# A change to a kernel

A Trainium2 kernel in Tile for eight cores. Each change is traced through the code before it is run; then its result is given, and at the end why.

## The inputs

From the reference program:

~~~python
D_MODEL = 1024
BATCH = 1
SEQ = 256
DEPTH = 2
HEAD_DIM = 64
A_HEADS = 4
A_WIDTH = A_HEADS * HEAD_DIM
B_WIDTH = 256
SHORT_CONV = 3
C_WIDTH = 256
CONF_CONV = 31
D_Q_HEADS = 8
D_KV_HEADS = 2
D_GROUP = D_Q_HEADS // D_KV_HEADS
D_WIDTH = D_Q_HEADS * HEAD_DIM
D_KV_WIDTH = D_KV_HEADS * HEAD_DIM
WINDOW = 128
Q_BLOCK = 128
N_BRANCH = 4
REL_BUCKETS = 32
REL_MAX_DIST = 128
PLE_DIM = 256
D_FF = 2816
EPS = 1e-6
NEG_INF = -1e30
A_QKV_END = 3 * A_WIDTH
A_F_END = A_QKV_END + A_HEADS
B_END = A_F_END + 3 * B_WIDTH
C_END = B_END + 2 * C_WIDTH
D_END = C_END + D_WIDTH + 2 * D_KV_WIDTH
N_IN = D_END + N_BRANCH * D_MODEL
kernel_name = 'hybrid_gated_parallel_mixer'
_drawn_inputs = setup_float32
def setup_float32(seed: int = 0) -> dict:
    key = jax.random.key(0)
    ks = iter(jax.random.split(key, 48))
    def nrm(shape, scale):
        return scale * jax.random.normal(next(ks), shape, jnp.float32)
    def gain(shape):
        return 1.0 + nrm(shape, 0.05)
    D, F = D_MODEL, D_FF
    return {
        'x': nrm((BATCH, SEQ, D), 1.0),
        'p': nrm((DEPTH, BATCH, SEQ, PLE_DIM), 1.0),
        'ffn1_norm_pre': gain((DEPTH, D)),
        'ffn1_w_gu': nrm((DEPTH, D, 2 * F), D ** -0.5),
        'ffn1_w_down': nrm((DEPTH, F, D), F ** -0.5),
        'ffn1_norm_post': gain((DEPTH, D)),
        'mix_norm_pre': gain((DEPTH, D)),
        'w_in': nrm((DEPTH, D, N_IN), D ** -0.5),
        'b_forget': 3.0 + nrm((DEPTH, A_HEADS), 1.0),
        'b_gate': nrm((DEPTH, N_BRANCH * D), 0.1),
        'conv_short': nrm((DEPTH, SHORT_CONV, B_WIDTH), SHORT_CONV ** -0.5),
        'conv_dw': nrm((DEPTH, CONF_CONV, C_WIDTH), CONF_CONV ** -0.5),
        'conv_dw_bias': nrm((DEPTH, C_WIDTH), 0.02),
        'conv_ln_gain': gain((DEPTH, C_WIDTH)),
        'conv_ln_bias': nrm((DEPTH, C_WIDTH), 0.02),
        'attn_sinks': nrm((DEPTH, D_Q_HEADS), 0.5),
        'rel_bias': nrm((REL_BUCKETS, D_Q_HEADS), 0.5),
        'w_br_a': nrm((DEPTH, A_WIDTH, D), A_WIDTH ** -0.5),
        'w_br_b': nrm((DEPTH, B_WIDTH, D), B_WIDTH ** -0.5),
        'w_br_c': nrm((DEPTH, C_WIDTH, D), C_WIDTH ** -0.5),
        'w_br_d': nrm((DEPTH, D_WIDTH, D), D_WIDTH ** -0.5),
        'w_o': nrm((DEPTH, D, D), D ** -0.5),
        'mix_norm_post': gain((DEPTH, D)),
        'ffn2_norm_pre': gain((DEPTH, D)),
        'ffn2_w_gu': nrm((DEPTH, D, 2 * F), D ** -0.5),
        'ffn2_w_down': nrm((DEPTH, F, D), F ** -0.5),
        'ffn2_norm_post': gain((DEPTH, D)),
        'ple_norm_gate': gain((DEPTH, D)),
        'w_ple_gate': nrm((DEPTH, D, D), D ** -0.5),
        'w_ple': nrm((DEPTH, PLE_DIM, D), PLE_DIM ** -0.5),
        'ple_norm_post': gain((DEPTH, D)),
    }
def setup_float32(seed=0):
    import zlib
    import numpy as np
    out = dict(_drawn_inputs(seed))
    spreads = {}
    factors = {'conv_dw_bias': 2.863, 'conv_ln_bias': 6.015, 'attn_sinks': 8.0, 'ple_norm_gate': 6.13}
    for name, (base, spread) in spreads.items():
        noise = np.random.default_rng([zlib.crc32(name.encode()), seed]).standard_normal(out[name].shape)
        drawn = base * np.exp(spread * noise) if base else spread * noise
        out[name] = __import__('jax').numpy.asarray(drawn.astype(out[name].dtype))
    for name, factor in factors.items():
        out[name] = (out[name] * factor).astype(out[name].dtype)
    return out
def setup_inputs():
    return {k: jnp.asarray(v).astype(jnp.bfloat16) for k, v in setup_float32(0).items()}
~~~

## The kernel

This version passes the check below. Parts that the changes do not touch are left out, as marked.

~~~python
import math
import numpy as np
import ml_dtypes
import concourse.bass as bass
from concourse import mybir
BF = mybir.dt.bfloat16
F32 = mybir.dt.float32
I32 = mybir.dt.int32
ALU = mybir.AluOpType
AF = mybir.ActivationFunctionType
AX = mybir.AxisListType
ALL = ("core_a", "core_b", "hbm")
D = 1024
FL = 352
A_F = 768
B0 = 772
C0 = B0 + 768
D0 = C0 + 512
G0 = D0 + 768
EPS = 1e-6
NEG = -1e30
WINDOW = (2.6, 1.6)
SHARE = 0.65
DUTY = 0.6
EXL = (2.1, 1.5)
SPD = 1.0
HOP = 0.15
PR = dict(rn0=-3, rn1=-4, h1=1, gates=0, c=1, a=1, d=0, v=2, b=3, uc=-1, qk=0, fin=-1, down=-1, el=0, proj=-1,
          ple=-3, pp=5, pr=3, lag=0.0, keep=0, gwait=0, stag=3.0)
QK1, QK2, T3, TV, GT, F1 = 0, 128, 256, 384, 512, 1024
WIN_N = 1025
# ... lines 32 to 38 left out
        "w_br_c": (None, None, ALL),
        "w_br_d": (None, None, ALL),
        "attn_sinks": (None, ALL),
        "rel_bias": (None, ALL),
        "conv_short": (None, None, ALL),
        "conv_dw": (None, None, ALL),
        "conv_dw_bias": (None, ALL),
    }
def _consts():
    ident = np.eye(128, dtype=np.float32)
    j = np.arange(128)[:, None]
    kk = np.arange(256)[None, :]
    tri = (j <= kk).astype(np.float32)
    q = np.arange(128)[:, None]
    k = np.arange(128)[None, :]
    mask = np.where(k <= q, 0.0, NEG).astype(np.float32)
    dm = np.tile(np.eye(32, dtype=np.float32), (4, 1))
    oh = np.zeros((128, 384), dtype=np.float32)
    for i in range(383):
        dist = 255 - i
        if 0 <= dist < 128:
            if dist < 16:
                b = dist
            else:
                val = np.float32(np.log(np.float32(dist) / np.float32(16.0))) / np.float32(math.log(128 / 16)) * np.float32(16)
                b = min(16 + int(val), 31)
            oh[b, i] = 1.0
        else:
            oh[32, i] = NEG
    oh[32, 383] = NEG
    cj = ident - np.float32(1.0 / 256)
    sel = np.zeros((128, 128), dtype=np.float32)
    for r in range(32):
        sel[r, (r // 2) * 8 + 6 + r % 2] = 1.0
    return np.concatenate([ident, tri, mask, dm, oh, cj, sel], axis=1).astype(ml_dtypes.bfloat16)
def kernel(tc, ins, outs):
    nc = tc.nc
    V, S, P, T, SP = nc.vector, nc.scalar, nc.gpsimd, nc.tensor, nc.sync
    GROUPS = [list(range(8))]
    out = outs[0]
    from contextlib import ExitStack
    ctx = ExitStack()
    cst = ctx.enter_context(tc.tile_pool(name="cst", bufs=1))
    wp = ctx.enter_context(tc.tile_pool(name="wp", bufs=1))
    ap2 = ctx.enter_context(tc.tile_pool(name="act", bufs=1))
    hp = ctx.enter_context(tc.tile_pool(name="hp", bufs=2))
    sm = ctx.enter_context(tc.tile_pool(name="sm", bufs=4))
    pb = ctx.enter_context(tc.tile_pool(name="pb", bufs=6, space=bass.MemoryType.PSUM))
    pr_ = ctx.enter_context(tc.tile_pool(name="pr", bufs=1, space=bass.MemoryType.PSUM))
    dr = ctx.enter_context(tc.tile_pool(name="dr", bufs=1, space=bass.MemoryType.DRAM))
    blk = tc.block(name="net", schedule_with_timeline_sim=True)
    blk.__enter__()
    pid = SP.partition_id()
    S.preload_act_table_set("natural_log_exp_and_others")
    xs = cst.tile([32, 1024], BF, name="xs")
    for h in range(2):
        SP.dma_start(out=xs[16 * h:16 * h + 16, :], in_=ins["x"][0, bass.ds(pid * 16 + 128 * h, 16), :])
    tab = nc.inline_tensor(_consts(), name="ktab")
    cid = cst.tile([128, 128], BF, name="cid")
    S.dma_start(out=cid[:], in_=tab[:, 0:128])
    grow0 = cst.tile([16, 128], BF, name="grow0")
    S.dma_start(out=grow0[:], in_=ins["ffn1_norm_pre"].rearrange("l (c p) -> (l c) p", p=128))
    ident = cid[:]
    cn = cst.tile([128, 1184], BF, name="cn")
    P.dma_start(out=cn[:, 128:1184], in_=tab[:, 128:1184])
    tri, cmask = cn[:, 128:384], cn[:, 384:512]
    dmask = cn[:, 512:544]
    cJ, selB = cn[:, 928:1056], cn[0:32, 1056:1184]
    wgu, wdn, win, wbr, wo, wpg, wpl = {}, {}, {}, {}, {}, {}, {}
    bulk = []
    clock, arrive = [3.2], {}
    def ld(out, in_, x=1.0):
        d = SP.dma_start(out=out, in_=in_)
        n = 2
        for v in out.shape:
            n *= v
        cost = n * x / 330e3
        acc = 0.0
        if len(bulk) >= 6:
            for prev, c in reversed(bulk):
                acc += c
                if acc >= WINDOW[1 if 0 in win else 0]:
                    tc.add_manual_dep(d.ins, prev.ins.name,
                                      mybir.DependencyInfo(mybir.DependencyClass.Sync, mybir.DependencyReason.DATA),
                                      reason="pace the weight stream")
                    break
        bulk.append((d, cost))
        clock[0] += cost / SHARE
    def load_gu(f, L):
        t = wp.tile([128, 8, 704], BF, name=f"wgu{f}{L}", tag="wgu", bufs=3)
        src = ins[f"ffn{f}_w_gu"][L].rearrange("(k p) n -> p k n", p=128)
        for o, c in ((0, 0), (352, 2816)):
            for q in range(2):
                ld(t[:, 4 * q:4 * q + 4, o:o + 352], src[:, 4 * q:4 * q + 4, bass.ds(pid * FL + c, FL)])
        wgu[f, L] = t
        arrive["gu", f, L] = clock[0]
    def load_dn(f, L):
        t = wp.tile([128, 3, 1024], BF, name=f"wdn{f}{L}", tag="wdn", bufs=3)
        src = ins[f"ffn{f}_w_down"][L]
        ld(t[:, 0, :], src[0:128, :])
        ld(t[:, 1, :], src[128:256, :])
        ld(t[0:96, 2, :], src[256:352, :])
        wdn[f, L] = t
        arrive["dn", f, L] = clock[0]
    def load_win(L):
        t = wp.tile([128, 8, WIN_N], BF, name=f"win{L}", tag="win")
        src = ins["w_in"][L].rearrange("(k p) n -> p k n", p=128)
        def lw(dst, n, off):
            ld(t[:, :, dst:dst + n], src[:, :, bass.ds(off, n)], 2.2)
        lw(T3, 32, pid * 32 + C0)
        lw(T3 + 32, 32, pid * 32 + (C0 + 256))
        lw(T3 + 64, 32, pid * 32 + (B0 + 256))
        lw(T3 + 96, 32, pid * 32 + (B0 + 512))
        lw(QK1, 64, pid * 64 + D0)
        lw(QK1 + 64, 64, (pid // 2) * 64)
        lw(QK2, 64, (pid // 4) * 64 + (D0 + 512))
        lw(QK2 + 64, 64, (pid // 2) * 64 + 256)
        lw(F1, 1, (pid // 2) + A_F)
        lw(TV + 32, 64, (pid // 4) * 64 + (D0 + 640))
        lw(TV + 96, 32, pid * 32 + 512)
        lw(TV, 32, pid * 32 + B0)
        for b in range(4):
            for q in range(2):
                ld(t[:, 4 * q:4 * q + 4, GT + 128 * b:GT + 128 * b + 128],
                   src[:, 4 * q:4 * q + 4, bass.ds(pid * 128 + (G0 + 1024 * b), 128)], 2.0)
        win[L] = t
        arrive["win", L] = clock[0]
    def load_mix(L):
        t = wp.tile([128, 10, 128], BF, name=f"wbr{L}")
        ld(t[:, 0:4, :], ins["w_br_d"][L].rearrange("(q b) n -> q b n", b=4))
        ld(t[:, 4:6, :], ins["w_br_a"][L].rearrange("(q b) n -> q b n", b=2))
        ld(t[:, 6:8, :], ins["w_br_b"][L].rearrange("(q b) n -> q b n", b=2))
        ld(t[:, 8:10, :], ins["w_br_c"][L].rearrange("(q b) n -> q b n", b=2))
        wbr[L] = t
        t = wp.tile([128, 1024], BF, name=f"wo{L}")
        ld(t[:], ins["w_o"][L])
        wo[L] = t
        arrive["wo", L] = clock[0]
    def load_pg(L):
        t = wp.tile([128, 8, 1024], BF, name=f"wpg{L}")
        src = ins["w_ple_gate"][L].rearrange("(k p) n -> p k n", p=128)
        for q in range(8):
            ld(t[:, q:q + 1, :], src[:, q:q + 1, :])
        wpg[L] = t
        arrive["pg", L] = clock[0]
    def load_pl(L):
        t = wp.tile([128, 2, 1024], BF, name=f"wpl{L}")
        src = ins["w_ple"][L].rearrange("(k p) n -> p k n", p=128)
        for q in range(2):
            ld(t[:, q:q + 1, :], src[:, q:q + 1, :])
        wpl[L] = t
        arrive["pl", L] = clock[0]
    PE_, ACT_, DVE_ = 0, 1, 2
    LAG = PR["lag"]
    class Order:
        def __init__(self, banks):
            self.free = [0.0, 0.0, 0.0]
            self.tasks, self.ev, self.seq = [], {}, 0
            self.banks = [0.0] * banks
            self.last = None
        def add(self, gen, t, prio, parent=None):
            task = dict(gen=gen, t=t, prio=prio, req=None, parent=parent, kids=0, seq=self.seq, val=None)
            task["root"] = parent["root"] if parent else task["seq"]
            self.seq += 1
            self.tasks.append(task)
            self.step(task)
        def step(self, task):
            while True:
                try:
                    req = task["gen"].send(task["val"])
                except StopIteration:
                    self.tasks.remove(task)
                    p = task["parent"]
                    if p is not None:
                        p["kids"] -= 1
                        p["t"] = max(p["t"], task["t"])
                        if p["kids"] == 0:
                            p["req"] = ("go",)
                    return
                task["val"] = None
                k = req[0]
                if k == "set":
                    self.ev[req[1]] = task["t"]
                elif k == "prio":
                    task["prio"] += req[1]
                elif k == "lat":
                    task["t"] += req[1]
                elif k == "fork":
                    task["req"] = ("join",)
                    task["kids"] = len(req[1])
                    for g in req[1]:
                        pr = task["prio"]
                        if isinstance(g, tuple):
                            g, pr = g[0], pr + g[1]
                        self.add(g, task["t"], pr, task)
                    return
                elif k == "give":
                    self.banks.append(task["t"])
                else:
                    task["req"] = req
                    return
        def start(self, task):
            r = task["req"]
            if r[0] == "join":
                return None
            if r[0] == "go":
                return task["t"]
            if r[0] == "wait":
                return max(task["t"], self.ev[r[1]]) if r[1] in self.ev else None
            if r[0] == "bank":
                return max(task["t"], sorted(self.banks)[r[1]]) if len(self.banks) > r[1] else None
            t = task["t"]
            if r[0] == PE_ and task.get("pe") == t:
                t -= HOP
            return max(t, self.free[r[0]])
        def warm(self, s0):
            gap = s0 - self.free[PE_]
            ok = [b for b in self.banks if b <= self.free[PE_]]
            n = int(gap * DUTY / 0.135)
            if n < 1 or not ok or self.free[PE_] < 5.0:
                return
            w = pb.tile([128, 512], F32, name="bank")
            for _ in range(n):
                T.matmul(w[:, 0:256], lhsT=ones[:], rhs=wz[:], start=True, stop=True)
            self.banks.remove(max(ok))
            self.banks.append(self.free[PE_] + 0.135 * n + HOP)
        def run(self):
            while self.tasks:
                best = None
                for task in self.tasks:
                    s0 = self.start(task)
                    if s0 is None:
                        continue
                    lag = LAG if task["req"][0] == PE_ and task["prio"] > 0 and self.last != task["root"] else 0.0
                    key = (max(s0, task["t"] + lag), task["prio"], task["t"], task["seq"])
                    if best is None or key < best[0]:
                        best = (key, task)
                assert best is not None, [(k["req"], k["seq"]) for k in self.tasks]
                (s0, _, _, _), task = best
                r = task["req"]
                task["t"] = s0
                if r[0] == "bank":
                    self.banks.remove(min(self.banks))
                    task["val"] = pb.tile([128, 512], F32, name="bank")
                elif r[0] not in ("go", "wait"):
                    if r[0] == PE_:
                        self.last = task["root"]
                        self.warm(s0)
                    self.free[r[0]] = s0 + r[1]
                    task["t"] = s0 + r[1] + HOP
                    task["pe"] = task["t"] if r[0] == PE_ else None
                self.step(task)
    def mm(n, cols=128):
        return (PE_, n * (cols / 1950.0 + 0.002) * SPD)
    def act(n=128, ps=0):
        return (ACT_, 0.10 + n / 1200.0 - 0.05 * ps)
    def dve(n=128):
        return (DVE_, 0.07 + n / 960.0)
    BANK, LBANK, GIVE = ("bank", 0), ("bank", PR["keep"]), ("give",)
    EX = EXL
    ones = cst.tile([128, 128], BF, name="ones")
    V.memset(ones[:], 1.0)
    onesD = cst.tile([128, 128], BF, name="onesD")
    V.memset(onesD[:], 1.0 / 256)
    nJ = cst.tile([128, 128], BF, name="nJ")
    V.memset(nJ[:], -1.0 / 256)
    wz = cst.tile([128, 256], BF, name="wz")
    V.memset(wz[:], 0.0)
    epsb = cst.tile([128, 1], F32, name="epsb")
    V.memset(epsb[:], EPS)
    gt = cst.tile([128, 8, 2, 8], F32, name="gt")
    g0 = cst.tile([128, 16], F32, name="g0")
    upad, sqpad = [], []
    for h in range(2):
        t = cst.tile([128, 8, 32], BF, name=f"upad{h}")
        V.memset(t[:], 0.0)
        upad.append(t)
        t = cst.tile([128, 8, 32], BF, name=f"sqpad{h}")
        V.memset(t[:], 0.0)
        sqpad.append(t)
    x4s, x3s, vps = [], [], {}
    for L in range(2):
        t = cst.tile([128, 288], BF, name=f"x4{L}")
        V.memset(t[:], 0.0)
        x4s.append(t)
        t = cst.tile([96, 264], BF, name=f"x3{L}")
        V.memset(t[:], 0.0)
        x3s.append(t)
        for h in range(2):
            t = cst.tile([128, 2, 128], BF, name=f"vp{L}{h}")
            V.memset(t[:], 0.0)
            vps[L, h] = t
    def gain(i, L):
        if i == 0:
            return g0[:, 8 * L:8 * L + 8].unsqueeze(2).broadcast_to([128, 8, 16])
        return gt[:, i, L, :].unsqueeze(2).broadcast_to([128, 8, 16])
    def bc(r, n=16):
        return r[:].unsqueeze(1).broadcast_to([128, 8, n])
    def ag(h, dst, src, pattern="R p f -> S p R f", sizes=None):
        with tc.collective(replica_groups=GROUPS, shared_outs=[dst], sems=1, stream=f"h{h}") as cc:
            (recv,) = cc.sems
            inc = cc.remote_dma_broadcast_einops(dst, src, remote_sem=recv, repeat=pattern, sizes=sizes)
            cc.wait_inc(recv, inc, acquire=[dst])
    def a2a(h, dst, src):
        with tc.collective(replica_groups=GROUPS, shared_outs=[dst], sems=1, stream=f"h{h}") as cc:
            (recv,) = cc.sems
            inc = cc.remote_dma_broadcast_einops(dst, src, remote_sem=recv, rearrange="R p S f -> S p R f")
            cc.wait_inc(recv, inc, acquire=[dst])
    hs = [None, None]
    def rstd(s, sq, o, n=16):
        yield mm(8, n)
        for c in range(8):
            T.matmul(s[:, o:o + n], lhsT=ones[:], rhs=sq[:, c, :], start=(c == 0), stop=(c == 7))
        l = sm.tile([128, n], F32, name=f"rs_l{n}", bufs=6)
        yield act(n, 1)
        S.activation(l[:], s[:, o:o + n], AF.Ln, scale=1.0 / D, bias=epsb[:])
        r = sm.tile([128, n], F32, name=f"rs_r{n}", bufs=6)
        yield act(n)
        S.activation(r[:], l[:], AF.Exp, scale=-0.5)
        return r
    def pre_norm(h, gi, L, s, o, dst):
        hv = hs[h]
        sq = ap2.tile([128, 8, 16], BF, name=f"sq{h}")
        hg = ap2.tile([128, 8, 16], F32, name=f"hg{h}")
        yield act()
        S.activation(sq[:], hv[:], AF.Square)
        yield dve()
        V.tensor_tensor(hg[:], hv[:], gain(gi, L), ALU.mult)
        r = yield from rstd(s, sq, o)
        yield dve()
        first[h] = V.tensor_tensor(dst, hg[:], bc(r), ALU.mult)
    def gather_u(h, gi, L, s, o):
        u = ap2.tile([128, 8, 16], BF, name=f"u{h}")
        yield from pre_norm(h, gi, L, s, o, u[:])
        U = ap2.tile([128, 8, 8, 16], BF, name=f"U{h}", tag=f"U{h}")
        ag(h, U[:].rearrange("p r c t -> p r (c t)"), u[:].rearrange("p c t -> p (c t)"))
        yield ("set", ("U", h))
        yield ("lat", EX[L])
        return U
    def reduce_post(h, sA, gi, L, f):
        rv = ap2.tile([128, 8, 128], BF, name=f"rv{h}", tag=f"rv{h}")
# ... lines 380 to 385 left out
        sq = ap2.tile([128, 8, 16], BF, name=f"sq{h}")
        yield act(128, 1)
        S.activation(sq[:], fv, AF.Square)
        fg = ap2.tile([128, 8, 16], F32, name=f"hg{h}")
# ... lines 390 to 392 left out
        t = ap2.tile([128, 8, 16], F32, name=f"pt{h}")
        yield dve()
        V.tensor_tensor(t[:], fg[:], bc(r), ALU.mult)
        hn = hp.tile([128, 8, 16], F32, name=f"h{h}")
# ... lines 397 to 399 left out
    def norm_gather(h, sA, g1, g2, L):
        yield ("prio", RN[h])
        yield from reduce_post(h, sA, g1, L, fb[h])
        U = yield from gather_u(h, g2, L, fb[h], 160)
        yield ("prio", -RN[h])
        return U
    def out_proj(h, lhs, rhs, nk, last=None, res=None):
        sA = ap2.tile([128, 8, 8, 16], BF, name=f"sA{h}", tag=f"sA{h}")
        if res is not None:
            res.append(sA)
        uid[0] += 1
        u = uid[0]
        bk = {}
        def mmul(c0, m, ks):
            for k in ks:
                T.matmul(bk[c0][:, 128 * (m - c0):128 * (m - c0) + 128], lhsT=lhs(m, k), rhs=rhs(k),
                         start=(k == 0), stop=(k == nk - 1))
        def pe():
            groups = ((0, 4), (4, 6), (6, 8))
            early = set()
            if last is not None:
                for c0, c1 in groups:
                    if c0 == 6:
                        bk[c0] = fb[h]
                    else:
                        bk[c0] = yield BANK
                    yield mm(nk - 1)
                    mmul(c0, c0, range(nk - 1))
                yield ("wait", last)
            for c0, c1 in groups:
                if last is None:
                    if c0 == 6:
                        bk[c0] = fb[h]
                    else:
                        bk[c0] = yield BANK
                for m in range(c0, c1):
                    ks = range(nk - 1, nk) if last is not None and m == c0 else range(nk)
                    yield mm(len(ks))
                    mmul(c0, m, ks)
                yield ("set", (u, c0))
        left = {0: 1, 4: 1, 6: 2}
        def evac(b, c0, c1, eng):
            yield ("wait", (u, b))
            src = bk[b][:, 128 * (c0 - b):128 * (c1 - b)].rearrange("p (c s t) -> p s c t", c=c1 - c0, s=8)
            yield act(128 * (c1 - c0)) if eng is S else dve(128 * (c1 - c0))
            (S.copy if eng is S else V.tensor_copy)(sA[:, :, c0:c1, :], src)
            left[b] -= 1
            if left[b] == 0 and b != 6:
                yield GIVE
# ... lines 449 to 451 left out
    RN = (PR["rn0"], PR["rn1"])
    def ffn(h, U, f, L):
        wg, wd = wgu[f, L], wdn[f, L]
        hid = ap2.tile([128, 3, 128], BF, name=f"hid{h}")
# ... lines 456 to 458 left out
        def pe():
            yield ("wait", ("gu", f, L))
            for o, ms in ((0, (0, 1)), (0, (2,)), (352, (0, 1)), (352, (2,))):
                if (o, ms[0]) == (0, 2):
                    b = fb[h]
                else:
                    b = yield BANK
                bk[o, ms[0]] = b
                for m in ms:
                    n = 128 if m < 2 else 96
                    c = 128 * (m - ms[0])
                    for k in range(8):
                        if k % 4 == 0:
                            yield mm(4)
                        T.matmul(b[0:n, c:c + 128], lhsT=wg[:, k, o + 128 * m:o + 128 * m + n],
                                 rhs=U[:, :, k, :], start=(k == 0), stop=(k == 7))
                yield ("set", (u, o, ms[0]))
        def el(m, w):
            n = 128 if m < 2 else 96
            e = ap2.tile([128, w], F32, name=f"fe{h}{m}")
            t = ap2.tile([128, w], F32, name=f"ft{h}{m}")
            yield ("wait", (u, 0, m))
            g = bk[0, m][0:n, 0:w]
            yield act(w, 1)
            S.activation(e[0:n, :], g, AF.Exp, scale=-1.0)
            yield act(w)
            S.activation(e[0:n, :], e[0:n, :], AF.Ln, bias=1.0)
            yield act(w)
            S.activation(e[0:n, :], e[0:n, :], AF.Exp, scale=-1.0)
            yield dve(w)
            V.tensor_tensor(t[0:n, :], e[0:n, :], g, ALU.mult)
            if m == 0:
                yield GIVE
            yield ("wait", (u, 352, m))
            yield dve(w)
            V.tensor_tensor(hid[0:n, :, :].rearrange("p m t -> p (m t)")[:, 128 * m:128 * m + w], t[0:n, :],
                            bk[352, m][0:n, 0:w], ALU.mult)
            yield GIVE
            yield ("set", (u, "hid", m))
        kk = (128, 128, 96)
        def down():
            yield ("wait", (u, "hid", 0))
            yield ("wait", ("dn", f, L))
            return (yield from out_proj(h, lambda m, k: wd[0:kk[k], k, 128 * m:128 * m + 128],
                                        lambda k: hid[0:kk[k], k, :], 3, (u, "hid", 2), res))
        res = []
        yield ("fork", [pe(), (el(0, 256), PR["el"]), (el(2, 128), PR["el"]), (down(), PR["down"])])
        return res[0]
    grow = cst.tile([128, 128], BF, name="grow")
    srow = cst.tile([32, 128], BF, name="srow")
    V.memset(srow[:], 0.0)
    lng = cst.tile([128, 2, 2, 2], BF, name="lng")
    r4 = cst.tile([1, 4], BF, name="r4")
    rel = cst.tile([33, 1], BF, name="rel")
    V.memset(rel[32:33, :], 1.0)
    ps_ = cst.tile([32, 2, 256], BF, name="ps_")
    oh = cst.tile([33, 384], BF, name="oh")
    def small_loads_sp():
        for L in range(2):
            SP.dma_start(out=srow[4 * L:4 * L + 4, :],
                         in_=ins["b_gate"][L, :].rearrange("(b n) -> b n", b=4)[:, bass.ds(pid * 128, 128)])
        SP.dma_start(out=r4[:, 2:4], in_=ins["b_forget"].rearrange("l h -> h l")[bass.ds(pid // 2, 1), :])
        for L in range(2):
            for h in range(2):
                SP.dma_start(out=ps_[16 * h:16 * h + 16, L, :], in_=ins["p"][L, 0, bass.ds(pid * 16 + 128 * h, 16), :])
    gnames = ["ffn1_norm_pre", "ffn1_norm_post", "mix_norm_pre", "mix_norm_post",
              "ffn2_norm_pre", "ffn2_norm_post", "ple_norm_gate", "ple_norm_post"]
    small = [(grow[16 * i:16 * i + 16, :], ins[gnames[i]].rearrange("l (c p) -> (l c) p", p=128)) for i in (1, 2)]
    for L in range(2):
        small.append((srow[8 + 8 * L:8 + 8 * L + 7, :].rearrange("g (j c) -> g j c", j=4),
                      ins["conv_dw"][L, 0:28, :].rearrange("(g j) c -> g j c", j=4)))
        small.append((srow[8 + 8 * L + 7:8 + 8 * L + 8, 0:96].rearrange("g (j c) -> g j c", j=3),
                      ins["conv_dw"][L, 28:31, :].rearrange("(g j) c -> g j c", j=3)))
    NPRE = len(small)
    small += [(grow[16 * i:16 * i + 16, :], ins[gnames[i]].rearrange("l (c p) -> (l c) p", p=128))
              for i in (0, 3, 4, 5, 6, 7)]
    for L in range(2):
        small.append((srow[24 + L:25 + L, 0:96].rearrange("g (j c) -> g j c", j=3), ins["conv_short"][L:L + 1, :, :]))
    small.append((srow[26:28, 0:32], ins["conv_dw_bias"][:, :]))
    small.append((r4[:, 0:2], ins["attn_sinks"].rearrange("l o -> o l")))
    small.append((lng[:, 0], ins["conv_ln_gain"].rearrange("l (q b) -> q l b", b=2)))
    small.append((lng[:, 1], ins["conv_ln_bias"].rearrange("l (q b) -> q l b", b=2)))
    def small_loads(a, b, after=None):
        for o, i in small[a:b]:
            d = P.dma_start(out=o, in_=i)
            if after is not None:
                tc.add_manual_dep(d.ins, after.ins.name,
                                  mybir.DependencyInfo(mybir.DependencyClass.Sync, mybir.DependencyReason.DATA),
                                  reason="behind the first exchange")
    st = cst.tile([128, 32], F32, name="st")
    cdw, csh, bm = [], [], []
    lnn = cst.tile([128, 2, 2, 2], F32, name="lnn")
    lnp = cst.tile([128, 2, 2, 2], F32, name="lnp")
    sc4 = cst.tile([128, 4], F32, name="sc4")
    pT = cst.tile([128, 2, 2, 32], BF, name="pT")
    pn = [None, None]
    def prep_gains():
        b = yield BANK
        yield mm(1)
        T.matmul(b[:, 0:128], lhsT=grow[:], rhs=ident, start=True, stop=True)
        gv = gt[:].rearrange("p n l c -> p n (l c)")
        ptv = b[:, 0:128].rearrange("p (n m) -> p n m", n=8)
        yield dve()
        V.tensor_copy(gv, ptv)
        for i in (1, 5):
            yield dve(16)
            V.tensor_scalar(gv[:, i:i + 1], ptv[:, i:i + 1], 0.5, None, ALU.mult)
        yield GIVE
    def prep_mix():
        b = yield BANK
        yield mm(1)
        T.matmul(b[:, 0:32], lhsT=srow[:], rhs=cid[0:32, 0:32], start=True, stop=True)
        yield dve(32)
        V.tensor_copy(st[:], b[:, 0:32])
        yield dve(8)
        V.tensor_scalar(st[:, 0:8], b[:, 0:8], -1.0, None, ALU.mult)
        yield mm(1)
        T.matmul(b[:, 32:36], lhsT=ones[0:1, :], rhs=r4[:], start=True, stop=True)
        yield dve(8)
        V.tensor_copy(sc4[:], b[:, 32:36])
        yield GIVE
        for L in range(2):
            t = cst.tile([128, 8, 32], BF, name=f"cdw{L}")
            yield dve(256)
            V.tensor_tensor(t[:], dmask.unsqueeze(1).broadcast_to([128, 8, 32]),
                            st[:, 8 + 8 * L:16 + 8 * L].unsqueeze(2).broadcast_to([128, 8, 32]), ALU.mult)
            cdw.append(t)
            t = cst.tile([96, 32], BF, name=f"csh{L}")
            yield dve(32)
            V.tensor_scalar(t[:], cn[0:96, 512:544], st[0:96, 24 + L:25 + L], None, ALU.mult)
            csh.append(t)
        yield dve(8)
        V.tensor_scalar(lnn[:], lng[:], -1.0, None, ALU.mult)
        yield dve(8)
        V.tensor_copy(lnp[:], lng[:])
        yield ("set", "prepc")
        for L in range(2):
            t = cst.tile([128, 257], BF, name=f"bm{L}")
# ... lines 597 to 599 left out
            V.tensor_copy(t[:, 256:257], sc4[:, L:L + 1])
            bm.append(t)
        yield ("set", "prep")
    def prep_p():
        b = yield BANK
        yield mm(4, 32)
        for L in range(2):
            for k in range(2):
                o = 32 * (2 * L + k)
                T.matmul(b[:, o:o + 32], lhsT=ps_[:, L, 128 * k:128 * k + 128], rhs=cid[0:32, 0:32], start=True, stop=True)
        yield dve()
        V.tensor_copy(pT[:].rearrange("p l k t -> p (l k t)"), b[:, 0:128])
        yield GIVE
        yield ("set", "pT")
    def ple_proj(L):
# ... lines 615 to 623 left out
        sq = ap2.tile([128, 8, 32], BF, name="sqp")
        yield act(256)
        S.activation(sq[:], bv, AF.Square)
        pg = ap2.tile([128, 8, 32], F32, name="pgp")
# ... lines 628 to 630 left out
        t = cst.tile([128, 8, 32], F32, name=f"pn{L}")
# ... lines 632 to 637 left out
    GO = (0, 1, 3, 2)
    def mixer(h, U, L):
        w = win[L]
        x4, x3 = x4s[L], x3s[L]
        K = (h, L)
# ... lines 643 to 646 left out
        uc = ap2.tile([128, 8, 128], BF, name=f"uc{h}", tag=f"rv{h}")
        kT = ap2.tile([128, 128], BF, name=f"kT{h}")
        qT = ap2.tile([128, 128], BF, name=f"qT{h}")
        lh = ap2.tile([128, 2, 128], BF, name=f"lh{h}")
        vp = vps[L, h]
        kTs[h], lhs_[h] = kT, lh
        gth = ap2.tile([128, 4, 128], BF, name=f"gth{h}")
        Yc = ap2.tile([128, 2, 128], BF, name=f"Yc{h}")
        Yd = ap2.tile([128, 8, 128], BF, name=f"Yd{h}")
        yc2 = ap2.tile([128, 2, 128], BF, name=f"yc2{h}")
        yps_, fz_ = {}, {}
        def proj(b, o, c0, m):
            for k in range(8):
                T.matmul(b[0:m, o:o + 128], lhsT=w[:, k, c0:c0 + m], rhs=U[:, :, k, :], start=(k == 0), stop=(k == 7))
# ... lines 661 to 680 left out
        def ucopy():
            yield dve(128)
            V.tensor_copy(uc[:, 0:4, :].rearrange("p c (r t) -> p c r t", r=8), U[:, :, 0:4, :].rearrange("p r c t -> p c r t"))
            yield dve(128)
            V.tensor_copy(uc[:, 4:8, :].rearrange("p c (r t) -> p c r t", r=8), U[:, :, 4:8, :].rearrange("p r c t -> p c r t"))
            yield ("set", ("uc", K))
        def gates():
            yield ("wait", (("V", "D", "A")[PR["gwait"]], K))
            gb = yield LBANK
            e = ap2.tile([128, 512], F32, name=f"ge{h}")
# ... lines 691 to 708 left out
        def br_c():
# ... lines 710 to 713 left out
            eb = ap2.tile([32, 128], F32, name=f"eb{h}")
# ... lines 715 to 732 left out
            yc = ap2.tile([32, 128], BF, name=f"yc{h}")
# ... lines 734 to 738 left out
            for s in range(2):
                T.matmul(cb[:, 128 * s:128 * s + 128], lhsT=cJ,
                         rhs=Yc[:, s, :], start=True, stop=False)
                T.matmul(cb[:, 128 * s:128 * s + 128], lhsT=nJ[:], rhs=Yc[:, 1 - s, :], start=False, stop=True)
            sqc = ap2.tile([128, 2, 128], BF, name=f"sqc{h}")
            yield act(256, 1)
# ... lines 745 to 748 left out
            rb = ap2.tile([128, 128], F32, name=f"rb{h}")
# ... lines 750 to 754 left out
            def half(i):
                xc = ap2.tile([128, 128], F32, name=f"xc{h}{i}")
                yield dve()
                V.scalar_tensor_tensor(xc[:], cb[:, 128 * i:128 * i + 128], lnp[:, 0, L, i:i + 1], rb[:], ALU.mult, ALU.mult)
                ec = ap2.tile([128, 128], F32, name=f"ec{h}{i}")
# ... lines 760 to 768 left out
        def br_b():
# ... lines 770 to 773 left out
            cgs = ap2.tile([32, 128], F32, name=f"cgs{h}")
# ... lines 775 to 783 left out
            bgs = ap2.tile([32, 128], F32, name=f"bgs{h}")
# ... lines 785 to 790 left out
            yield mm(1)
            T.matmul(yps[0:32, 128:256], lhsT=csh[L][:], rhs=x3[:, 128 * h:128 * h + 128], start=True, stop=True)
            ybt = ap2.tile([32, 128], BF, name=f"ybt{h}")
            yield dve()
            V.tensor_tensor(ybt[:], yps[0:32, 128:256], bgs[:], ALU.mult)
            yield mm(1)
            T.matmul(yps[:, 0:128], lhsT=selB, rhs=ybt[:], start=True, stop=False)
            yield ("set", ("B", K))
        def qk():
            yield ("wait", ("K", K))
            yield act(128, 1)
            S.activation(qT[:], qb[:, 0:128], AF.Copy, scale=0.125)
            yield act(128, 1)
            S.copy(kT[:], qb[:, 128:256])
            yield GIVE
            yield ("set", ("qk", K))
        def vv():
            yield ("wait", ("F", K))
            nz = sm.tile([128, 1], F32, name="lf_z")
# ... lines 810 to 812 left out
            zm = sm.tile([128, 1], F32, name="lf_m")
            yield dve(8)
            V.scalar_tensor_tensor(zm[:], nz[:], -1.0, nz[:], ALU.mult, ALU.min)
            e = sm.tile([128, 1], F32, name="lf_e")
            yield act(8)
            S.activation(e[:], zm[:], AF.Exp)
            y = sm.tile([128, 1], F32, name="lf_y")
            yield act(8)
            S.activation(y[:], e[:], AF.Ln, bias=1.0)
            nlf = sm.tile([128, 1], F32, name="lf_n")
# ... lines 823 to 829 left out
        def vcopy():
            yield ("wait", ("V", K))
            vf = ap2.tile([128, 128], BF, name=f"vf{h}")
            yield dve()
            V.tensor_copy(vf[:], vb[:, 0:128])
            yield mm(1)
            T.matmul(vb[:, 128:256], lhsT=vf[:], rhs=ident, start=True, stop=True)
            v8 = vp[:].rearrange("k x (p e) -> k x p e", e=8)
            yield dve(64)
# ... lines 839 to 842 left out
        def head(br):
            yield ("wait", ("qk", K))
            yield ("wait", "prep" if br == "d" else ("lh", K))
            s = yield BANK
            x = 0 if br == "d" else 1
            if br == "d":
                n = nk + 1
                yield mm(3 * (h + 1))
                T.matmul(s[:, 0:n], lhsT=ident, rhs=bm[L][:, 256 - nk:257], start=True, stop=False)
            else:
                n = nk
                yield mm(5 * (h + 1))
# ... lines 855 to 862 left out
            mx = sm.tile([128, 1], F32, name="mx")
            yield dve(n)
            V.tensor_reduce(mx[:], s[:, 0:n], AX.X, ALU.max, negate=True)
            pr = ap2.tile([128, 257], BF, name=f"pr{br}{h}")
            ssum = sm.tile([128, 1], F32, name="ssum")
            yield (ACT_, 0.25 + n / 1100.0)
            S.activation(pr[:, 0:n], s[:, 0:n], AF.Exp, bias=mx[:], accum_out=ssum[:])
            ri = sm.tile([128, 1], F32, name="ri")
            yield dve(8)
            V.reciprocal(ri[:], ssum[:])
            dg = ap2.tile([128, 128], BF, name=f"dg{br}{h}")
# ... lines 874 to 876 left out
            for j in range(h + 1):
                T.matmul(s[:, 128 * j:128 * j + 128], lhsT=pr[:, 128 * j:128 * j + 128], rhs=dg[:], start=True, stop=True)
            pts = ap2.tile([128, 256], BF, name=f"pts{br}{h}")
            if br == "d":
                yield act(nk, 1)
                S.copy(pts[:, 0:nk], s[:, 0:nk])
            else:
                yield dve(nk)
                V.tensor_copy(pts[:, 0:nk], s[:, 0:nk])
            yield GIVE
            yield ("wait", ("vp", K))
            yield ("wait", ("B", K) if br == "d" else ("D", K))
            yield mm(h + 1)
            for j in range(h + 1):
                T.matmul(yps_[0][:, 0:128], lhsT=vps[L, j][:, x, :], rhs=pts[:, 128 * j:128 * j + 128],
                         start=False, stop=(br == "a" and j == h))
            yield ("set", ("D", K) if br == "d" else ("A", K))
        def attn():
            yield ("fork", [(head("d"), PR["d"]), (head("a"), PR["a"])])
            yT = ap2.tile([128, 128], BF, name=f"yT{h}")
            yield dve()
            V.tensor_copy(yT[:], yps_[0][:, 0:128])
            ag(h, Yd[:], yT[:], "R (p b) t -> S (R p) b t", dict(b=8))
            yield ("lat", EX[L])
            yield ("set", ("Yd", K))
        def free_qv():
            yield ("wait", ("xb", K))
            yield ("wait", ("glu", K))
            yield GIVE
            for k in ("vp", "lh", "B"):
                yield ("wait", (k, K))
            yield GIVE
        m4 = ap2.tile([128, 4, 128], BF, name=f"m4{h}")
        m1 = ap2.tile([128, 128], BF, name=f"m1{h}")
        bbs = {}
        wb = wbr[L]
        def fin():
# ... lines 914 to 916 left out
            for o, lst in ((0, (4, 5)), (128, (6, 7)), (256, (0, 1, 2, 3))):
                yield mm(len(lst))
                for i, b in enumerate(lst):
                    T.matmul(bb[:, o:o + 128], lhsT=wb[:, b, :], rhs=Yd[:, b, :], start=(i == 0), stop=(i == len(lst) - 1))
            yield ("wait", ("gth", K))
            yield dve(384)
# ... lines 923 to 928 left out
        def gates2():
            yield from gates()
            yield ("set", ("gth", K))
# ... lines 932 to 945 left out
    def ple(h, L, f):
        up, sq = upad[h], sqpad[h]
        hv = hs[h]
        negr = sm.tile([128, 1], F32, name="ple_n")
        b = yield BANK
        def stats():
# ... lines 952 to 958 left out
            l = sm.tile([128, 1], F32, name="ple_l")
            yield act(8)
            S.activation(l[:], f[:, 200:201], AF.Ln, scale=1.0 / D, bias=epsb[:])
            r = sm.tile([128, 1], F32, name="ple_r")
# ... lines 963 to 966 left out
        def gate():
            yield dve()
            V.tensor_tensor(up[:, :, 0:16], hv[:], gain(6, L), ALU.mult)
            yield ("wait", ("pg", L))
            yield mm(8, 256)
            for j in range(4):
                for k in range(8):
                    T.matmul(b[32 * j:32 * j + 32, 0:256], lhsT=up[:, k, :], rhs=wpg[L][:, k, 256 * j:256 * j + 256],
                             start=(k == 0), stop=(k == 7), tile_position=(0, 32 * j))
        yield ("fork", [gate(), stats()])
        tg = ap2.tile([128, 256], BF, name=f"tg{h}")
        pe = ap2.tile([128, 256], F32, name=f"pe{h}")
        yield act(256, 1)
        S.activation(pe[:], b[:, 0:256], AF.Exp, scale=negr[:])
        yield act(256)
        S.activation(pe[:], pe[:], AF.Ln, bias=1.0)
        yield act(256)
        S.activation(tg[:], pe[:], AF.Exp, scale=-1.0)
        yield mm(2)
        for e in range(2):
            T.matmul(b[:, 256 + 128 * e:384 + 128 * e], lhsT=tg[:, 128 * e:128 * e + 128], rhs=ident, start=True, stop=True)
        t = ap2.tile([128, 8, 16], F32, name=f"pt{h}")
        tv = b[:, 256:512].rearrange("p (e j t) -> p e j t", e=2, j=4)
        yield ("wait", f"pn{L}")
        for e in range(2):
            yield dve(64)
            V.tensor_tensor(t[:].rearrange("p (j e) t -> p e j t", e=2)[:, e], tv[:, e, :, 0:16],
                            pn[L][:, :, 16 * h:16 * h + 16].rearrange("p (j e) t -> p e j t", e=2)[:, e], ALU.mult)
        yield GIVE
        hn = hp.tile([128, 8, 16], F32, name=f"h{h}")
        yield dve()
        V.tensor_tensor(hn[:], hs[h][:], t[:], ALU.add)
        hs[h] = hn
    ident = cid[:]
    first = {}
    def stream(h):
        for L in range(2):
            yield ("prio", RN[h])
            U = yield from gather_u(h, 0, L, fb[h], 0)
            yield ("prio", -RN[h])
            sA = yield from ffn(h, U, 1, L)
            U = yield from norm_gather(h, sA, 1, 2, L)
            sA = yield from mixer(h, U, L)
            U = yield from norm_gather(h, sA, 3, 4, L)
            sA = yield from ffn(h, U, 2, L)
            yield ("prio", PR["ple"])
            yield from reduce_post(h, sA, 5, L, fb[h])
            yield from ple(h, L, fb[h])
            yield ("prio", -PR["ple"])
        hb = ap2.tile([128, 8, 16], BF, name=f"hb{h}")
        yield dve()
        V.tensor_copy(hb[:], hs[h][:])
        ob = [None, None]
        ob[0] = yield BANK
        ob[1] = yield BANK
        yield mm(8)
        for c in range(8):
            T.matmul(ob[c // 4][0:16, 128 * (c % 4):128 * (c % 4) + 128], lhsT=hb[:, c, :], rhs=ident, start=True, stop=True)
        ot = ap2.tile([16, 1024], BF, name=f"ot{h}", tag=f"sA{h}")
        yield act(512)
        S.copy(ot[:, 0:512], ob[0][0:16, :])
        yield dve(512)
        V.tensor_copy(ot[:, 512:1024], ob[1][0:16, :])
        yield GIVE
        yield GIVE
        O = ap2.tile([128, 1024], BF, name=f"O{h}", tag=f"U{h}")
        ag(h, O[:], ot[:], "R t f -> S (R t) f")
        SP.dma_start(out=out[0, 128 * h:128 * h + 128, :], in_=O[:])
    def prep():
        yield ("wait", ("U", 1))
        small_loads(NPRE, len(small), first[1])
        yield ("lat", 7.0)
        yield from prep_gains()
        yield ("lat", 2.0)
        yield from prep_mix()
        yield from prep_p()
    def loads():
        load_win(0)
        SP.dma_start(out=base[:], in_=scr[127:127 + 128 * 383].rearrange("(q i) -> q i", i=383)[:, 0:256])
        load_mix(0)
        load_gu(2, 0)
        load_dn(2, 0)
        load_pl(0)
        load_pg(0)
        load_gu(1, 1)
        load_dn(1, 1)
        load_win(1)
        load_mix(1)
        load_gu(2, 1)
        load_dn(2, 1)
        load_pl(1)
        load_pg(1)
    relb = cst.tile([33, 128], BF, name="relb")
    tz = cst.tile([128, 384], BF, name="tz")
    base = cst.tile([128, 256], BF, name="bmb")
    scr = dr.tile([128 * 384], BF, name="scr")
    S.dma_start(out=rel[0:32, :], in_=ins["rel_bias"][:, :])
    S.dma_start(out=oh[:], in_=tab[0:33, 544:928])
    load_gu(1, 0)
    load_dn(1, 0)
    small_loads_sp()
    ms = tc.manual_schedule(engines={mybir.EngineType.PE, mybir.EngineType.Activation, mybir.EngineType.DVE})
    ms.__enter__()
    order = Order(6)
    fb = [pr_.tile([128, 512], F32, name=f"fb{h}") for h in range(2)]
    xp = fb[0]
    wu = pb.tile([128, 512], F32, name="bank")
    for _ in range(10):
        T.matmul(wu[:, 0:256], lhsT=ones[:], rhs=wz[:], start=True, stop=True)
    tzp = pb.tile([128, 512], F32, name="bank")
    V.tensor_copy(relb[:], rel[:].broadcast_to([33, 128]))
    T.matmul(xp[:, 256:272], lhsT=grow0[:], rhs=cid[0:16, 0:16], start=True, stop=True)
    V.tensor_copy(g0[:], xp[:, 256:272])
    for c in range(8):
        T.matmul(xp[:, 32 * c:32 * c + 32], lhsT=xs[:, 128 * c:128 * c + 128], rhs=cid[0:32, 0:32], start=True, stop=True)
    for h in range(2):
        t = hp.tile([128, 8, 16], F32, name=f"h{h}")
        V.tensor_copy(t[:], xp[:, 0:256].rearrange("p (c x) -> p c x", c=8)[:, :, 16 * h:16 * h + 16])
        hs[h] = t
    T.matmul(tzp[:, 0:384], lhsT=relb[:], rhs=oh[:], start=True, stop=True)
    V.tensor_copy(tz[:], tzp[:, 0:384])
    SP.dma_start(out=scr[:].rearrange("(q i) -> q i", i=384), in_=tz[:])
    loads()
    small_loads(0, NPRE)
    order.ev.update(arrive)
    order.add(stream(0), 4.0, 0)
    order.add(stream(1), 4.0 + PR["stag"], PR["h1"])
    order.add(prep(), 0.0, PR["pr"])
    order.add(ple_proj(0), 0.0, PR["pp"])
    order.add(ple_proj(1), 0.0, PR["pp"])
    order.run()
    ms.__exit__(None, None, None)
    blk.__exit__(None, None, None)
    ctx.close()
~~~

## The check

Each version is built for the chip and then run in the instruction-level simulator with its race detector on. The run must end, and the outputs must be finite and agree with the reference within bounds. A version can fail by a data race, a semaphore race, a deadlock, NaN or inf, wrong values, a read of memory that it has not written, or a refusal by the build. The simulator fills memory that was never written with NaN and refuses most reads of bytes that still belong to an earlier tile. Tile gives a tile its slot at its first write; tiles of one tag take their slots in the order in which the code first writes them, while other ready work may be reordered; a deadlock over slots is found when the kernel is built.

## Change 1, to the kernel above

~~~diff
--- before.py
+++ after.py
@@ -100,7 +100,6 @@
     S.dma_start(out=grow0[:], in_=ins["ffn1_norm_pre"].rearrange("l (c p) -> (l c) p", p=128))
     ident = cid[:]
     cn = cst.tile([128, 1184], BF, name="cn")
-    P.dma_start(out=cn[:, 128:1184], in_=tab[:, 128:1184])
     tri, cmask = cn[:, 128:384], cn[:, 384:512]
     dmask = cn[:, 512:544]
     cJ, selB = cn[:, 928:1056], cn[0:32, 1056:1184]
@@ -114,7 +113,7 @@
             n *= v
         cost = n * x / 330e3
         acc = 0.0
-        if len(bulk) >= 6:
+        if len(bulk) >= 4:
             for prev, c in reversed(bulk):
                 acc += c
                 if acc >= WINDOW[1 if 0 in win else 0]:
@@ -254,7 +253,7 @@
         def warm(self, s0):
             gap = s0 - self.free[PE_]
             ok = [b for b in self.banks if b <= self.free[PE_]]
-            n = int(gap * DUTY / 0.135)
+            n = int(gap * (DUTY if s0 > 12 else 1.1) / 0.135)
             if n < 1 or not ok or self.free[PE_] < 5.0:
                 return
             w = pb.tile([128, 512], F32, name="bank")
@@ -529,7 +528,8 @@
                       ins["conv_dw"][L, 0:28, :].rearrange("(g j) c -> g j c", j=4)))
         small.append((srow[8 + 8 * L + 7:8 + 8 * L + 8, 0:96].rearrange("g (j c) -> g j c", j=3),
                       ins["conv_dw"][L, 28:31, :].rearrange("(g j) c -> g j c", j=3)))
-    NPRE = len(small)
+    small.append((cn[:, 128:1184], tab[:, 128:1184]))
+    NPRE = 0
     small += [(grow[16 * i:16 * i + 16, :], ins[gnames[i]].rearrange("l (c p) -> (l c) p", p=128))
               for i in (0, 3, 4, 5, 6, 7)]
     for L in range(2):
@@ -1033,6 +1033,13 @@
         ag(h, O[:], ot[:], "R t f -> S (R t) f")
         SP.dma_start(out=out[0, 128 * h:128 * h + 128, :], in_=O[:])
     def prep():
+        yield ("wait", ("U", 0))
+        yield mm(3)
+        T.matmul(tzp[:, 0:384], lhsT=relb[:], rhs=oh[:], start=True, stop=True)
+        yield dve(384)
+        V.tensor_copy(tz[:], tzp[:, 0:384])
+        loads()
+        order.ev.update(arrive)
         yield ("wait", ("U", 1))
         small_loads(NPRE, len(small), first[1])
         yield ("lat", 7.0)
@@ -1042,8 +1049,9 @@
         yield from prep_p()
     def loads():
         load_win(0)
+        SP.dma_start(out=scr[:].rearrange("(q i) -> q i", i=384), in_=tz[:])
+        load_mix(0)
         SP.dma_start(out=base[:], in_=scr[127:127 + 128 * 383].rearrange("(q i) -> q i", i=383)[:, 0:256])
-        load_mix(0)
         load_gu(2, 0)
         load_dn(2, 0)
         load_pl(0)
@@ -1071,7 +1079,7 @@
     fb = [pr_.tile([128, 512], F32, name=f"fb{h}") for h in range(2)]
     xp = fb[0]
     wu = pb.tile([128, 512], F32, name="bank")
-    for _ in range(10):
+    for _ in range(14):
         T.matmul(wu[:, 0:256], lhsT=ones[:], rhs=wz[:], start=True, stop=True)
     tzp = pb.tile([128, 512], F32, name="bank")
     V.tensor_copy(relb[:], rel[:].broadcast_to([33, 128]))
@@ -1083,11 +1091,6 @@
         t = hp.tile([128, 8, 16], F32, name=f"h{h}")
         V.tensor_copy(t[:], xp[:, 0:256].rearrange("p (c x) -> p c x", c=8)[:, :, 16 * h:16 * h + 16])
         hs[h] = t
-    T.matmul(tzp[:, 0:384], lhsT=relb[:], rhs=oh[:], start=True, stop=True)
-    V.tensor_copy(tz[:], tzp[:, 0:384])
-    SP.dma_start(out=scr[:].rearrange("(q i) -> q i", i=384), in_=tz[:])
-    loads()
-    small_loads(0, NPRE)
     order.ev.update(arrive)
     order.add(stream(0), 4.0, 0)
     order.add(stream(1), 4.0 + PR["stag"], PR["h1"])
~~~

### Trace

1. The hunks in order.
 - The `P.dma_start` into `cn[:, 128:1184]` leaves the top of the kernel.
 - `ld` paces from 4 earlier loads instead of 6.
 - `warm` uses factor 1.1 instead of `DUTY` while `s0 <= 12`.
 - `small` gains the `cn` load after 2 `grow` and 4 `srow` entries, and `NPRE` becomes 0.
 - `prep` now waits on `("U", 0)`, writes `tzp` (tag "bank", pool `pb`, 6 slots), copies it to `tz`, calls `loads()` and updates `order.ev`.
 - In `loads`, the `scr` write comes after `load_win(0)` and the `base` read after `load_mix(0)`.
 - The `wu` warm-up goes from 10 to 14 matmuls.
 - The straight-line `tzp`/`tz`/`scr`/`loads`/`small_loads(0, NPRE)` block goes.

2. `cn`: is it read before its new write is traced? It is written by `small_loads(NPRE, len(small), first[1])`, now `small[0:]`, after `("wait", ("U", 1))`. Readers are `dmask` and `cn[0:96, 512:544]` in `prep_mix`, which `prep` runs after `small_loads`, and `cJ`, `selB` and presumably `tri` and `cmask` in the mixer or in `prep_mix`. Stream 0 reaches its mixer only after an ffn, a reduce and another gather. `br_b` also reads `csh[L]`, which `prep_mix` appends. `cid` is its own tile with its own DMA, so `ident` and the early transposes do not touch `cn`. The bytes are the same 1056 columns as before. Tile therefore sees the write ahead of every printed read.

3. `grow` and `srow`: the six earlier entries now also wait for `first[1]`. `grow` is read whole by `prep_gains`, which already followed the other six gain loads in the same call; `srow` is read by `prep_mix`, later still. The `V.memset(srow[:], 0.0)` is traced earlier. `first[1]` exists, because `pre_norm(1, ...)` sets it before `gather_u` yields `("set", ("U", 1))`. Could this dependency form a cycle? `first[1]` needs `hg`, `g0`, and the `rstd` result; `g0` comes from `grow0`, loaded on the ACT queue. No small load feeds it. The cycle does not exist.

4. The order model at the start, by numbers. Stream 0 starts at 4.0. Square takes 0.207, giving 4.36 with HOP; the gain multiply takes 0.203, giving 4.71. The `rstd` matmuls take 8*(16/1950+0.002) = 0.082, so `free[PE_]` is 4.79. Ln, Exp and the multiply bring the task to about 5.77, and `("U", 0)` is set there. `prep` wakes at 5.77 and asks `mm(3)`; `warm` returns because 4.79 < 5.0. PE is then free at about 5.98; `dve(384)` runs 6.13 to 6.60, and `loads()` is called at once. Stream 1 starts at 7.0, and stream 0 leaves its `lat` at about 7.87. Thus `win[0]`, `wbr[0]`, and the ffn2 weights are in their dictionaries before stream 0 enters its mixer; its first ffn needs only `wgu[1, 0]` and `wdn[1, 0]`, loaded before the order starts.

5. Does `tzp` overfill the bank slots? `Order(6)` counts all six, and `tzp` takes none in that count. `tzp` is created early but gets its slot at its matmul in `prep`. At 5.77 both streams use only `fb[0]` and `fb[1]`, and `wu` has no accessor after its 14 matmuls. `ple_proj` could hold banks only if its left-out lines take one before waiting; even one per task leaves slots. `tzp` is released after `V.tensor_copy(tz[:], ...)`, which stands on the vector queue ahead of ffn work.

6. Could a seventh tile wait on `tzp` in a ring? The `tz` copy depends on the `tzp` matmul, which depends on `relb` and `oh`. `relb` comes from `rel`, whose rows 0 to 31 are loaded on ACT and row 32 memset; `oh` is an ACT DMA from `tab`. None needs a later PE instruction. Any later bank that has to wait for this slot waits for a copy that can run. No ring forms.

7. The new `warm` factor. Stream 1's first matmul is asked at about 7.71: gap 1.73, n = int(1.73*1.1/0.135) = 14. A `w` tile takes a slot with 14 complete start/stop matmuls on `ones` and `wz`, both memset. Its bank goes back at 5.98+0.135*14+0.15. With factor 1.1 the fill exceeds the gap by up to 10 percent, which only delays PE. After 12 the factor is `DUTY` again. The `wu` count is likewise only time.

8. `tz`, `scr`, `base`. In trace order: `tz` copy, `load_win(0)`, the write of `scr`, `load_mix(0)`, the read into `base`. The Trainium skill's DMA page says DMAs on one queue are not ordered by issue, so the read must wait on the write's completion; Tile tracks the `dr` tile's write then read and places that wait. Bounds: the last read element is 127+127*383+255 = 49023, below 49152, and the write covers all 128*384. The reader of `base` lies in or after `prep_mix`, after `loads()`.

9. Weight slots with `loads()` moved. `wgu` has 3 slots and 4 tiles; `win` has 1 slot and 2 tiles. `load_win(1)` is still traced before the mixer's reads of `win[0]`, but releases depend on all accessors of a tile, wherever traced. SP then holds `load_win(1)` until layer 0's mixer is through. Layer 0 needs `win0`, `wbr0`, `wo0`, `gu(2,0)`, `dn(2,0)`, `pl0` and `pg0`, all ahead of it in `loads`. `gu(2,1)`, the fourth `wgu` tile, waits for readers of `gu(1,0)`, which need nothing later. The queue drains.

10. Pacing at 4: `load_gu(1, 0)` makes four entries, so `load_dn` gets the first candidate dependency, always on an earlier load on the list. Forward-only edges cannot close a loop among themselves, and layer 0's loads are all ahead of `load_win(1)` in `loads`.

11. Names. `tzp`, `tz`, `scr`, `base`, `order`, `loads` are closure variables assigned before `order.run()`. `prep`'s first step at `order.add` stops at its wait. One open point: `ple_proj(L)` is stepped at `add`, before `wpl[L]` now exists. Its first lines are left out, so whether it touches `wpl` before a wait is not shown. If it waits on `("pl", L)` or `"pT"` first, `start` returns None until `prep` supplies the event, and the assertion holds because the streams can run.

12. New operands: the `tzp` matmul writes 384 fp32 columns, 1536 bytes, within one bank, and its copy is a vector read of PSUM into SBUF. SBUF sizes do not change.

13. Weighing: the riskiest new access is `tzp`'s uncounted slot, closed by the `tz` copy directly after its matmul, while the streams hold no counted bank. The remaining risk is the unseen head of `ple_proj`. No printed line leads to a fault, so the forecast is that the version passes.

Verdict before the run: it passes the check (chance of passing: 82 in 100).

### Result

The version passed the check.

## Why change 1 passed

A near version read memory that it had not written, or went out of bounds:

~~~text
concourse.bass_interp.WorkerFailure: Worker process crashed during simulation: 1 (exit code 1), 2 (exit code 1), 3 (exit code 1), 4 (exit code 1), 5 (exit code 1), 6 (exit code 1), 7 (exit code 1), 8 (exit code 1)
Worker 1 raised RuntimeError: Attempt to read data for sbuf tensor tz_180 (id: 42) accessed memory that's uninitialized
(The other workers' errors are in this exception's `raised`, and on stderr.)
~~~

From that version to this one:

~~~diff
--- before.py
+++ after.py
@@ -1039,4 +1039,6 @@
         yield dve(384)
         V.tensor_copy(tz[:], tzp[:, 0:384])
+        loads()
+        order.ev.update(arrive)
         yield ("wait", ("U", 1))
         small_loads(NPRE, len(small), first[1])
@@ -1090,5 +1092,4 @@
         V.tensor_copy(t[:], xp[:, 0:256].rearrange("p (c x) -> p c x", c=8)[:, :, 16 * h:16 * h + 16])
         hs[h] = t
-    loads()
     order.ev.update(arrive)
     order.add(stream(0), 4.0, 0)
~~~

The change could most easily break at the relative-bias table. The write of `scr` from `tz` now sits inside `loads()`, while the only write of `tz`, `V.tensor_copy(tz[:], tzp[:, 0:384])`, moved into `prep()`. Tile derives its dependencies from the order in which the code emits instructions, so the DMA reading `tz` must be emitted after that copy.

In this version `loads()` is called on the line after the copy, so the reader follows its writer and a wait can be placed. In the near version `loads()` ran straight-line, before `order.add(prep(), ...)`. `prep()` stops at `("wait", ("U", 0))` until `order.run()`, so the DMA was emitted first, with no writer to wait for. The message names exactly that tile: `sbuf tensor tz_180`, "uninitialized".

The rule comes from the message and from the code's order. The price of the later call is that `win[0]`, `wbr[0]` and the rest must exist before a stream takes them. In the order model `prep` calls `loads()` at about 6.1, and stream 0 leaves its `lat` at about 7.87, so this holds too. `order.ev.update(arrive)` after the call supplies the load events that later waits name.

On a chip. No chip run of this version is shown, and a pass in the simulator leaves that open.

The trace in hindsight. Steps 4 and 8 decided it: step 4 puts `loads()` behind the copy, and step 8 lists "`tz` copy, `load_win(0)`, the write of `scr`". Step 13 nevertheless names the uncounted `tzp` slot as the riskiest access, where the near run shows it was the emission order of `tz`. Step 5 guesses about `ple_proj` taking a bank, and step 11 rests on its left-out first lines. The pass settles that `ple_proj` does not fail on a missing `wpl[L]`, and that no slot deadlock arises; both would show when the kernel is built.

To carry over. When a write moves into a generator that runs later, check that every helper emitting a read of that tile is called after the write in emission order, and that names the helper fills exist before their first use.
